# A change to a kernel

A Trainium2 kernel in Tile for eight cores. Each change is traced through the code before it is run; then its result is given, and at the end why.

## The inputs

From the reference program:

~~~python
D_MODEL = 1024
BATCH = 1
SEQ = 256
DEPTH = 2
N_A = DEPTH // 2
PLE_DIM = 256
NORM_EPS = 1e-6
L2_EPS = 1e-6
GDN_QK_HEADS = 8
GDN_V_HEADS = 16
GDN_HEAD_DIM = 128
GDN_CONV = 4
GDN_CHUNK = 64
GDN_QK_W = GDN_QK_HEADS * GDN_HEAD_DIM
GDN_V_W = GDN_V_HEADS * GDN_HEAD_DIM
GDN_CONV_W = 2 * GDN_QK_W + GDN_V_W
GDN_IN_W = GDN_CONV_W + GDN_V_W + 2 * GDN_V_HEADS
NSA_HEADS = 16
NSA_GROUPS = 4
NSA_HEAD_DIM = 64
NSA_REP = NSA_HEADS // NSA_GROUPS
CMP_BLOCK = 32
CMP_STRIDE = 16
CMP_HIDDEN = 256
SEL_BLOCK = 64
SEL_TOPK = 16
WINDOW = 512
Q_BLOCK = 128
FORCED_SCORE = 1e4
NSA_Q_W = NSA_HEADS * NSA_HEAD_DIM
NSA_QG_W = NSA_Q_W + 3 * NSA_HEADS
NSA_KV_W = 6 * NSA_GROUPS * NSA_HEAD_DIM
FFN_HIDDEN = ((8 * D_MODEL + 3 * 256 - 1) // (3 * 256)) * 256
kernel_name = "yoco_gdn_nsa_hybrid"
_drawn_inputs = setup_float32
def setup_float32(seed: int = 0) -> dict:
    key = jax.random.key(0)
    ks = jax.random.split(key, 24)
    f32 = jnp.float32
    n_b = DEPTH - N_A
    def nrm(k, shape, fan_in):
        return jax.random.normal(k, shape, f32) * (fan_in ** -0.5)
    def gain(k, shape):
        return 1.0 + 0.05 * jax.random.normal(k, shape, f32)
    dt = jnp.exp(jax.random.uniform(ks[10], (N_A, GDN_V_HEADS), f32, math.log(1e-3), math.log(1e-1)))
    return {
        "x": jax.random.normal(ks[0], (BATCH, SEQ, D_MODEL), f32),
        "p": jax.random.normal(ks[1], (DEPTH, BATCH, SEQ, PLE_DIM), f32),
        "mix_pre_norm": gain(ks[2], (DEPTH, D_MODEL)),
        "mix_post_norm": gain(ks[3], (DEPTH, D_MODEL)),
        "ffn_pre_norm": gain(ks[4], (DEPTH, D_MODEL)),
        "ffn_post_norm": gain(ks[5], (DEPTH, D_MODEL)),
        "gdn_w_in": nrm(ks[6], (N_A, D_MODEL, GDN_IN_W), D_MODEL),
        "gdn_conv_w": nrm(ks[7], (N_A, GDN_CONV, GDN_CONV_W), GDN_CONV),
        "gdn_a_log": jnp.log(jax.random.uniform(ks[8], (N_A, GDN_V_HEADS), f32, 1.0, 16.0)),
        "gdn_dt_bias": dt + jnp.log(-jnp.expm1(-dt)),
        "gdn_o_norm": gain(ks[9], (N_A, GDN_HEAD_DIM)),
        "gdn_w_out": nrm(ks[11], (N_A, GDN_V_W, D_MODEL), GDN_V_W),
        "kv_norm": gain(ks[12], (D_MODEL,)),
        "kv_w": nrm(ks[13], (D_MODEL, NSA_KV_W), D_MODEL),
        "cmp_pos": 0.1 * jax.random.normal(ks[14], (2, CMP_BLOCK, NSA_HEAD_DIM), f32),
        "cmp_w1": nrm(ks[15], (2, CMP_BLOCK * NSA_HEAD_DIM, CMP_HIDDEN), CMP_BLOCK * NSA_HEAD_DIM),
        "cmp_w2": nrm(ks[16], (2, CMP_HIDDEN, NSA_HEAD_DIM), CMP_HIDDEN),
        "nsa_w_qg": nrm(ks[17], (n_b, D_MODEL, NSA_QG_W), D_MODEL),
        "nsa_w_o": nrm(ks[18], (n_b, NSA_Q_W, D_MODEL), NSA_Q_W),
        "ffn_w_in": nrm(ks[19], (DEPTH, D_MODEL, 2 * FFN_HIDDEN), D_MODEL),
        "ffn_w_out": nrm(ks[20], (DEPTH, FFN_HIDDEN, D_MODEL), FFN_HIDDEN),
        "ple_w_in": nrm(ks[21], (DEPTH, PLE_DIM, D_MODEL), PLE_DIM),
        "ple_w_gate": nrm(ks[22], (DEPTH, D_MODEL, D_MODEL), D_MODEL),
    }
def setup_float32(seed=0):
    import zlib
    import numpy as np
    out = dict(_drawn_inputs(seed))
    spreads = {}
    factors = {}
    for name, (base, spread) in spreads.items():
        noise = np.random.default_rng([zlib.crc32(name.encode()), seed]).standard_normal(out[name].shape)
        drawn = base * np.exp(spread * noise) if base else spread * noise
        out[name] = __import__('jax').numpy.asarray(drawn.astype(out[name].dtype))
    for name, factor in factors.items():
        out[name] = (out[name] * factor).astype(out[name].dtype)
    return out
def setup_inputs():
    return {k: jnp.asarray(v).astype(jnp.bfloat16) for k, v in setup_float32(0).items()}
~~~

## The kernel

This version passes the check below. Parts that the changes do not touch are left out, as marked.

~~~python
import math
from concourse import mybir
import concourse.bass as bass
F32 = mybir.dt.float32
BF = mybir.dt.bfloat16
AF = mybir.ActivationFunctionType
OP = mybir.AluOpType
AX = mybir.AxisListType
EIGHT = ("core_a", "core_b", "hbm")
LNEXP = "natural_log_exp_and_others"
SILU = "silu_and_others"
NEG = -1.0e30
def input_shard_spec():
    return {
        "p": (None, None, EIGHT, None),
        "gdn_w_out": (None, EIGHT, None),
        "nsa_w_o": (None, EIGHT, None),
        "ffn_w_out": (None, EIGHT, None),
    }
def kernel(tc, ins, outs):
    nc = tc.nc
    out = outs[0]
# ... lines 23 to 28 left out
    ):
        def ps(name, dt=F32, tag="bank"):
            return PP.tile([128, 512 if dt == F32 else 1024], dt, name=name, tag=tag, bufs=5 if tag == "bank" else 1) if tag != "h2" else wbank
        def sb(shape, dt, name):
            return S.tile(shape, dt, name=name)
        def mm(o, l, r, start=True, stop=True):
            nc.tensor.matmul(o, lhsT=l, rhs=r, start=start, stop=stop)
        def tt(eng, o, a, b, op):
            eng.tensor_tensor(out=o, in0=a, in1=b, op=op)
        def ts(o, a, s1, op0, s2=None, op1=OP.bypass, eng=None):
            (eng or nc.vector).tensor_scalar(o, a, s1, s2, op0, op1)
        V, A, G, T = nc.vector, nc.scalar, nc.gpsimd, nc.tensor
        wsrc = S.tile([128, 512], BF, name="wsrc")
        V.memset(wsrc[:], 0.0)
        wbank = PP.tile([128, 512], F32, name="wbank", tag="wbank", bufs=1)
        def warm(n):
            for _ in range(n):
                mm(wbank[:], wsrc[:, 0:128], wsrc[:])
        def fill(n):
            for _ in range(n):
                mm(wbank[:, 0:256], wsrc[:, 0:128], wsrc[:, 0:256])
        def load(o, i):
            nc.sync.dma_start(out=o, in_=i)
        def gload(o, i):
            nc.gpsimd.dma_start(out=o, in_=i)
        x = ins["x"][0]
        x_sb = W.tile([128, 2, 1024], BF, name="x_sb", tag="xsb_hk")
        def aload(o, i):
            nc.scalar.dma_start(out=o, in_=i)
# ... lines 58 to 60 left out
        rowsG = W.tile([8, 128], BF, name="rowsG")
        rowsA = W.tile([8, 128], BF, name="rowsA")
        rowsV = W.tile([9, 128], BF, name="rowsV")
# ... lines 64 to 69 left out
        wba = W.tile([128, 8, 2, 2], BF, name="wba")
        wqkv = W.tile([128, 8, 512], BF, name="wqkv", tag="wqkv")
        wv, wq, wk = wqkv[:, :, 0:256], wqkv[:, :, 256:384], wqkv[:, :, 384:512]
        wz = W.tile([128, 8, 256], BF, name="wz", tag="wz")
# ... lines 74 to 82 left out
        wgo = W.tile([128, 2, 1024], BF, name="wgo")
        load(wgo[:], ins["gdn_w_out"][0].rearrange("(h p) n -> p h n", p=128))
        def ffn_in(i, k, tiles):
            fi = ins["ffn_w_in"][i].rearrange("(k p) n -> p k n", p=128)
            load(tiles[0][:, k : k + 4, :], fi[:, k : k + 4, bass.ds(pid * 352, 352)])
            load(tiles[1][:, k : k + 4, :], fi[:, k : k + 4, bass.ds(pid * 352 + 2816, 352)])
        def ffn_out(i):
            wo_ = W.tile([128, 3, 1024], BF, name=f"wfo{i}", tag="wfo")
            fo = ins["ffn_w_out"][i]
            load(wo_[:, 0:2, :], fo[0:256, :].rearrange("(t p) n -> p t n", p=128))
            load(wo_[0:96, 2, :], fo[256:352, :])
            return wo_
        def ffn_tiles(i):
            return W.tile([128, 8, 352], BF, name=f"wg{i}", tag="wg"), W.tile([128, 8, 352], BF, name=f"wu{i}", tag="wu")
        def load_ffn(i):
            tiles = ffn_tiles(i)
            for k in (0, 4):
                ffn_in(i, k, tiles)
            return tiles + (ffn_out(i),)
        def load_ple(i):
            pi_ = W.tile([128, 2, 1024], BF, name=f"wpi{i}", tag="wpi")
            load(pi_[:], ins["ple_w_in"][i].rearrange("(k p) n -> p k n", p=128))
            pg_ = W.tile([128, 8, 1024], BF, name=f"wpg{i}", tag="wpg")
            src = ins["ple_w_gate"][i].rearrange("(k p) n -> p k n", p=128)
            for k in range(0, 8, 2):
                load(pg_[:, k : k + 2, :], src[:, k : k + 2, :])
            return pi_, pg_
        qg = ins["nsa_w_qg"][0].rearrange("(k p) n -> p k n", p=128)
        wqg = W.tile([128, 8, 134], BF, name="wqg")
        load(wqg[:, :, 0:128], qg[:, :, bass.ds(pid * 128, 128)])
        load(wqg[:, :, 128:134], qg[:, :, bass.ds(pid * 6 + 1024, 6)])
        wkv = W.tile([128, 8, 6, 64], BF, name="wkv")
# ... lines 115 to 117 left out
        ffn_w = [load_ffn(0), None]
        ple_w = [load_ple(0), None]
        w1 = W.tile([128, 2, 16, 256], BF, name="w1")
        w2k = W.tile([128, 2, 2, 64], BF, name="w2k")
        w2v = W.tile([128, 2, 64], BF, name="w2v")
        wno = W.tile([128, 1024], BF, name="wno")
        def load_nsa(gate):
            V.tensor_copy(w1[0:1, 0, 0, 0:1], gate)
            for j in range(2):
                load(w1[:, j, :, :], ins["cmp_w1"][j].rearrange("(l p) n -> p l n", p=128))
            for j in range(2):
                load(w2k[:, :, j, :], ins["cmp_w2"][0].rearrange("(l p) n -> p l n", p=128))
            load(w2v[:], ins["cmp_w2"][1].rearrange("(l p) n -> p l n", p=128))
            load(wno[:], ins["nsa_w_o"][0])
        identf = sb([128, 128], F32, "identf")
        G.memset(identf[:], 1.0)
        G.affine_select(out=identf[:], in_=identf[:], pattern=[[1, 128]], compare_op=OP.is_equal, fill=0.0, base=0, channel_multiplier=-1)
        ident = sb([128, 128], BF, "ident")
        V.tensor_copy(ident[:], identf[:])
        U = sb([128, 128], BF, "U")
        G.memset(U[:], 1.0)
        G.affine_select(out=U[:], in_=U[:], pattern=[[1, 128]], compare_op=OP.is_ge, fill=0.0, base=0, channel_multiplier=-1)
        gload(rowsV[8:9, :], ins["gdn_o_norm"][:, :])
        ald = W.tile([128, 2, 2], BF, name="ald")
# ... lines 142 to 148 left out
        V.memset(ones_dv[:], 1.0 / 128)
        ones_d = sb([128, 128], BF, "ones_d")
        V.memset(ones_d[:], 1.0 / 1024)
        epst = sb([128, 1], F32, "epst")
        V.memset(epst[:], 1e-6)
        lndk = sb([128, 1], F32, "lndk")
        V.memset(lndk[:], -0.5 * math.log(128.0))
# ... lines 156 to 160 left out
        def lvl_half(s):
            return lvl[s][:].rearrange("p (b h r) -> p b h r", h=2, r=s)
# ... lines 163 to 165 left out
        G.affine_select(out=mstr[:], in_=mstr[:], pattern=[[1, 128]], compare_op=OP.is_gt, fill=NEG, base=0, channel_multiplier=-1)
        def masks(ss):
            for s in ss:
                nb = 64 // s
                mv = lvl_half(s)[:, :, 1, :]
                G.affine_select(out=mv, in_=mv, pattern=[[-2 * s, nb], [0, s]], compare_op=OP.is_ge, fill=0.0, base=0, channel_multiplier=1)
                G.affine_select(out=mv, in_=mv, pattern=[[2 * s, nb], [0, s]], compare_op=OP.is_ge, fill=0.0, base=s - 1, channel_multiplier=-1)
        masks((1,))
        rt = ps("rt", BF)
        warm(5)
        T.transpose(rt[:, 0:8], rowsG[:], ident[0:8, 0:8])
        g0 = sb([128, 8], F32, "g0")
        V.tensor_copy(g0[:], rt[:, 0:8])
        xT = S.tile([128, 8, 256], BF, name="xT", tag="sh0")
        ssx = sb([128, 2], F32, "ssx")
        junk = S.tile([128, 2, 1024], BF, name="xn", tag="diagP")
        rsx = sb([128, 2], F32, "rsx")
        for t in range(2):
            A.activation(junk[:, t, :], x_sb[:, t, :], AF.Square, accum_out=ssx[:, t : t + 1])
        A.activation(rsx[:], ssx[:], AF.Ln, bias=epst[:], scale=1.0 / 1024)
        A.activation(rsx[:], rsx[:], AF.Exp, scale=-0.5)
        for t in range(2):
# ... lines 188 to 200 left out
        onorm = colsA[:, 16:17]
        def gain(which, i):
            if which == 0:
                return cols[:, 0:8] if i else g0[:]
            b = 8 + 16 * (which - 1) + 8 * i
            return cols[:, b : b + 8]
        diag = S.tile([128, 4, 4, 128], BF, name="diag", tag="diagP")
        cbase = {0: (0, 1), 1: (4, 1), 2: (8, 2), 3: (9, 2)}
        def make_diag(tl, eng):
            b0, st_ = cbase[tl]
            c_ = colsA[:, b0 : b0 + 3 * st_ + 1 : st_]
            tt(eng, diag[:, tl], ident[:].unsqueeze(1).to_broadcast([128, 4, 128]), c_.unsqueeze(2).to_broadcast([128, 4, 128]), OP.mult)
        pc = S.tile([128, 4, 260], BF, name="pc", tag="sh1")
        V.memset(pc[:, :, 0:4], 0.0)
        silqk = S.tile([128, 2, 256], BF, name="silqk", tag="sh3")
        sqk = sb([128, 2, 256], BF, "sqk")
        silv = sb([128, 2, 256], BF, "silv")
        wsl = {0: (wq, 0), 1: (wk, 0), 2: (wv, 0), 3: (wv, 128)}
        def project(o, tl, k0=0, k1=8):
            w_, off = wsl[tl]
            for k in range(k0, k1):
                mm(o, w_[:, k, off : off + 128], xT[:, k, :], k == 0, k == 7)
        def scaled(tl, pj):
            tt(V, pc[:, tl, 4:260], pj, rB[:], OP.mult)
        def conv(o, tl):
            for j in range(4):
                mm(o, diag[:, tl, j, :], pc[:, tl, 1 + j : 257 + j], j == 0, j == 3)
        def sig_buf(name):
            return S.tile([128, 512], F32, name=name, tag="sig", bufs=2)
        def e_neg(o, src):
            A.activation(o, src, AF.Exp, scale=-1.0)
        def ln1(o):
            A.activation(o, o, AF.Ln, bias=one1[:])
# ... lines 234 to 264 left out
        V.scalar_tensor_tensor(out=ya[:], in0=yf, scalar=-1.0, in1=yf, op0=OP.mult, op1=OP.max)
# ... lines 266 to 270 left out
        rowsB = W.tile([96, 128], BF, name="rowsB")
# ... lines 272 to 283 left out
        V.scalar_tensor_tensor(out=sp[:].rearrange("p a b -> p (a b)"), in0=yf, scalar=0.0, in1=ya[:], op0=OP.max, op1=OP.add)
        gt = sb([128, 2, 2], F32, "gt")
        V.scalar_tensor_tensor(out=gt[:], in0=sp[:, 1, :].rearrange("p (t h) -> p t h", t=2), scalar=-1.0, in1=ea[:].unsqueeze(1).to_broadcast([128, 2, 2]), op0=OP.mult, op1=OP.mult)
# ... lines 287 to 290 left out
        def cumulated(o, i, stop):
            for j in range(2):
                mm(o, g2[:, j, i : i + 1].to_broadcast([128, 128]), U[:], False, stop and j == 1)
# ... lines 294 to 316 left out
        V.scalar_tensor_tensor(out=bias1[:], in0=gcum, scalar=-1.0, in1=sp[:, 0, :], op0=OP.mult, op1=OP.subtract)
# ... lines 318 to 323 left out
        rqk = S.tile([128, 512], F32, name="rqk", tag="rqk")
# ... lines 325 to 344 left out
        DX = S.tile([128, 4, 128], BF, name="DX", tag="sh2")
        E10 = sb([128, 2, 128], BF, "E10")
        AT = sb([128, 4, 128], BF, "AT")
        TT = [None, None]
        D = [None, None]
        def two(ap):
            return ap.unsqueeze(1).to_broadcast([128, 2, 128])
        levels = (2, 4, 8, 16, 32, 64)
        a0 = S.tile([128, 4, 128], BF, name="ATs", tag="ATs", bufs=3)
        tr = []
        for n in range(2):
            an = AT[:, 2 * n : 2 * n + 2, :]
            tt(V, an, two(gr[:, n * 128 : n * 128 + 128]), DTb[:, 2 * n : 2 * n + 2, :], OP.mult)
            ts_ = S.tile([128, 2, 128], BF, name=f"Y{n}f", tag=f"Yf{n}")
# ... lines 359 to 367 left out
            d_ = S.tile([128, 2, 128], BF, name=f"D{n}", tag=f"D{n}")
# ... lines 369 to 375 left out
        for n in range(2):
            TT[n] = S.tile([128, 2, 128], BF, name=f"DTr{n}", tag=f"DTr{n}")
# ... lines 378 to 381 left out
        def masked(L, eng):
            a_ = S.tile([128, 4, 128], BF, name="ATs", tag="ATs", bufs=3)
            tt(eng, a_[:], AT[:], lvl[levels[L]][:].unsqueeze(1).to_broadcast([128, 4, 128]), OP.mult)
            ATs[L] = a_
        masked(1, G)
        masked(2, G)
        def half(ap, s, e):
            return ap.rearrange("p h (b e r) -> p (h b) e r", e=2, r=s)[:, :, e, :]
        def compact(p_, s):
            return p_[:, 0:128].rearrange("p (c r) -> p c r", r=s)
# ... lines 392 to 399 left out
        def fold_keys(f0, f1):
            if f0 == 0:
                held["wkd"] = W.tile([128, 8, 2, 2, 64], BF, name="wkd", tag="wqkv")
            for i_, j in list(enumerate((2, 4, 0, 1)))[f0:f1]:
                tt(G, held["wkd"][:, :, i_ // 2, i_ % 2, :], wkv[:, :, j, :], kvg.unsqueeze(2).to_broadcast([128, 8, 64]), OP.mult)
        def fold_rest():
            held["wvv"] = wvv = W.tile([128, 8, 2, 64], BF, name="wvv", tag="wz")
            for i_, j in enumerate((3, 5)):
                tt(G, wvv[:, :, i_, :], wkv[:, :, j, :], kvg.unsqueeze(2).to_broadcast([128, 8, 64]), OP.mult)
            q8 = sb([128, 8], F32, "q8")
            G.tensor_scalar(q8[:], gain(0, 1), 0.125, 1.0, OP.mult, OP.mult)
            tt(G, wqg[:, :, 0:128], wqg[:, :, 0:128], q8[:].unsqueeze(2).to_broadcast([128, 8, 128]), OP.mult)
            tt(G, wqg[:, :, 128:134], wqg[:, :, 128:134], gain(0, 1).unsqueeze(2).to_broadcast([128, 8, 6]), OP.mult)
        zq = iter([(h, k) for h in range(2) for k in range(8)])
        def project_z_some(n):
            for _ in range(n):
                h, k = next(zq)
                mm(held["pz", h][:, 0:256], wz[:, k, h * 128 : h * 128 + 128], xT[:, k, :], k == 0, k == 7)
        def conv_part(o, tl, j0, j1):
            for j in range(j0, j1):
                mm(o, diag[:, tl, j, :], pc[:, tl, 1 + j : 257 + j], j == 0, j == 3)
        def tok_major(n):
            if n == 0:
                held["tkp"] = ps("tkp", BF, tag="h1")
            for h in range(2 if n < 2 else 0):
                o_ = (n * 2 + h) * 128
                T.transpose(held["tkp"][:, o_ : o_ + 128], silv[:, h, n * 128 : n * 128 + 128], ident[:])
            if n == 2:
                T.transpose(held["tkp"][:, 512:608], rowsB[:], ident[0:96, 0:96])
        def vtok_copy(n):
            A.copy(vtok[:, 2 * n : 2 * n + 2, :].rearrange("p a b -> p (a b)"), held["tkp"][:, 256 * n : 256 * n + 256])
        def pj0(k0, k1):
            if k0 == 0:
                held["pj0"] = ps("pj0", tag="h2")
            project(held["pj0"][:, 0:256], 0, k0, k1)
        def conv_q(j0, j1):
            if j0 == 0:
                held["cq"] = ps("cq", tag="h0")
            conv_part(held["cq"][:, 0:256], 0, j0, j1)
        def eq1():
            held["eq"] = sig_buf("eq")[:, 0:256]
            e_neg(held["eq"], held["cq"][:, 0:256])
        def silq():
            tt(V, silqk[:, 0, :], held["cq"][:, 0:256], held["eq"], OP.mult)
        def start_z0():
            held["pz", 0] = ps("pz0", tag="h2")
        def start_z1():
            held["pz", 1] = ps("pz1", tag="h1")
        def seq(*fs):
            def run():
                for f in fs:
                    f()
            return run
        def none():
            pass
        def zscale(h):
            tt(V, zs[:, h], held["pz", h][:, 0:256], rB[:], OP.mult)
        def ez(f, h):
            if "ez" not in held:
                held["ez"] = sig_buf("ez")
            e_ = held["ez"][:, h * 256 : h * 256 + 256]
            if f == 0:
                e_neg(e_, zg[:, h * 256 : h * 256 + 256])
            elif f == 1:
                ln1(e_)
            else:
                e_neg(e_, e_)
        def zscale(h):
            tt(V, zs[:, h], held["pz", h][:, 0:256], rB[:], OP.mult)
        def ez(f, h):
            if "ez" not in held:
                held["ez"] = sig_buf("ez")
            e_ = held["ez"][:, h * 256 : h * 256 + 256]
            if f == 0:
                e_neg(e_, zg[:, h * 256 : h * 256 + 256])
            elif f == 1:
                ln1(e_)
            else:
                e_neg(e_, e_)
        PE_A = {
# ... lines 480 to 486 left out
        PE_B = {
# ... lines 488 to 494 left out
        ACT_A = {
# ... lines 496 to 502 left out
        ACT_B = {
# ... lines 504 to 510 left out
        DVE_F = {
# ... lines 512 to 518 left out
        def norm_q():
            held["nq"] = nq = ps("nq", tag="h0")
            mm(nq[:, 0:256], ones[:], sqk[:, 0, :])
        def lv_p1(n, L):
            s = levels[L]
            p_ = ps("p1")
            for h in range(2):
                mm(p_[:, h * 64 : h * 64 + 64].rearrange("p (c r) -> p c r", r=s), ATs[L][:, 2 * n + h, :], half(D[n][:, h : h + 1, :], s, 0))
            y_ = S.tile([128, 128], BF, name=f"Y{n}", tag=f"Y{n}")
            V.tensor_copy(y_[:], p_[:, 0:128])
            held["Y", n] = y_
        def lv_p3(n, L):
            s = levels[L]
            p_ = ps("p3")
            mm(compact(p_, s), ident[:], half(D[n][:], s, 0), True, False)
            for h in range(2):
                mm(p_[:, h * 64 : h * 64 + 64], TT[n][:, h, :], held["Y", n][:, h * 64 : h * 64 + 64], False, h == 1)
            A.copy(half(D[n][:], s, 0), compact(p_, s))
        def lv_pT(n, L):
            s = levels[L]
            p_ = ps("pT")
            for h in range(2):
                mm(p_[:, h * 64 : h * 64 + 64].rearrange("p (c r) -> p c r", r=s), D[n][:, h, :], half(ident[:].unsqueeze(1), s, 1))
            (V.tensor_copy if n else A.copy)(half(TT[n][:], s, 1), compact(p_, s))
# ... lines 543 to 560 left out
        xo = W.tile([32, 1024], BF, name="xo")
        gload(xo[:], x[bass.ds(gpid * 32, 32), :])
        pr = W.tile([64, 256], BF, name="pr")
# ... lines 564 to 566 left out
        G.affine_select(out=cm[:, 128:256], in_=cm[:, 128:256], pattern=[[-1, 128]], compare_op=OP.is_ge, fill=NEG, base=0, channel_multiplier=1)
# ... lines 568 to 573 left out
        G.affine_select(out=cvalid[:], in_=cvalid[:], pattern=[[0, 1]], compare_op=OP.is_ge, fill=0.0, base=-31, channel_multiplier=1)
# ... lines 575 to 616 left out
        og = sb([128, 2, 256], BF, "og")
        ro = S.tile([128, 512], F32, name="ro", tag="rqk")
# ... lines 619 to 639 left out
        def xbuf(n, shape=(128, 8, 256)):
            return W.tile(list(shape), BF, name=n)
        rbuf = [xbuf(f"rx{i}") for i in range(7)]
        rout = W.tile([128, 8, 256], BF, name="rout")
        with tc.collective(replica_groups=[list(range(8))], shared_outs=[b[:] for b in rbuf] + [rout[:]], sems=16) as cc:
            rhalf = {i: [rbuf[i][:, 0:4, :].rearrange("p a f -> p (a f)").rearrange("p (s f) -> p s f", s=8), rbuf[i][:, 4:8, :].rearrange("p a f -> p (a f)").rearrange("p (s f) -> p s f", s=8)] for i in range(7)}
            hsem = {i: [cc.sems[i], cc.sems[8 + i]] for i in range(8)}
            def ag(i, sends, n=9):
                warm(n)
                for hf in range(2):
                    cc.wait_inc(hsem[i][hf], 16, acquire=[rhalf[i][hf]])
                return [rhalf[i][hf].rearrange("p r (k t) -> p r k t", k=4) for hf in range(2)]
            def chunk(nv, k):
                return nv[k // 4][:, :, k % 4, :]
            h0 = sb([128, 8, 32], F32, "h0")
            pT = sb([128, 2, 64], BF, "pT")
            def own_rows():
                xop = ps("xop", BF)
                for k in range(8):
                    T.transpose(xop[:, k * 32 : k * 32 + 32], xo[:, k * 128 : k * 128 + 128], ident[0:32, 0:32])
                A.copy(h0[:], xop[:, 0:256].rearrange("p (k c) -> p k c", k=8))
                pp_ = ps("ppT", BF)
                for k in range(2):
                    T.transpose(pp_[:, k * 64 : k * 64 + 64], pr[:, k * 128 : k * 128 + 128], ident[0:64, 0:64])
                A.copy(pT[:], pp_[:, 0:128].rearrange("p (k c) -> p k c", k=2))
            def out_proj(i, kparts, table=None, during=None):
                for hf in range(2):
                    send = S.tile([128, 8, 4, 32], BF, name=f"send{hf}", tag=f"send{hf}")
                    pos = [ps("po0"), ps("po1")]
                    order = [(j, c2) for j in range(len(kparts) - 1) for c2 in range(2)]
                    order += [(len(kparts) - 1, c2) for c2 in range(2)]
                    for j, c2 in order:
                        for c in range(2):
                            m = 4 * hf + 2 * c2 + c
                            w_, mv_ = kparts[j]
                            mm(pos[c2][:, c * 256 : c * 256 + 256], w_[:, m * 128 : m * 128 + 128], mv_, j == 0 and c == 0, j == len(kparts) - 1 and c == 1)
                    for c2 in range(2):
                        po = pos[c2]
                        dstv = send[:, :, 2 * c2 : 2 * c2 + 2, :].rearrange("p s c t -> p c s t")
                        srcv = po[:].rearrange("p (c s t) -> p c s t", c=2, s=8)
                        if c2 % 2:
                            A.copy(dstv, srcv)
                        else:
                            V.tensor_copy(dstv, srcv)
                    cc.remote_dma_broadcast_einops(rhalf[i][hf], send[:].rearrange("p s c t -> p s (c t)"), remote_sem=hsem[i][hf], rearrange="R P S F -> S P R F")
                if table is not None:
                    A.preload_act_table_set(table)
                if during is not None:
                    during()
                else:
                    warm(9)
                acc = ps("acc")
                for hf in range(2):
                    cc.wait_inc(hsem[i][hf], 16, acquire=[rhalf[i][hf]])
                    for j in range(8):
                        mm(acc[:, hf * 128 : hf * 128 + 128], ident[:], rhalf[i][hf][:, j, :], j == 0, j == 7)
                return acc
            def rstd_of(sq, name):
                st = ps("st")
                for k in range(8):
                    mm(st[:, 0:32], ones_d[:], sq[:, k * 32 : k * 32 + 32], k == 0, k == 7)
                r = S.tile([128, 32], F32, name=name, tag="rstd", bufs=4)
                A.activation(r[:], st[:, 0:32], AF.Ln, bias=epst[:])
                A.activation(r[:], r[:], AF.Exp, scale=-0.5)
                return r[:].unsqueeze(1).to_broadcast([128, 8, 32])
            def gb8(g):
                return g.unsqueeze(2).to_broadcast([128, 8, 32])
            def v3(ap):
                return ap.rearrange("p (k t) -> p k t", k=8)
            def post_norm(acc, g, name):
                sq = S.tile([128, 256], BF, name="sq", tag="sq", bufs=4)
                A.activation(sq[:], acc[:, 0:256], AF.Square)
                mg = S.tile([128, 8, 32], BF, name="mg", tag="mg", bufs=2)
                tt(V, mg[:], v3(acc[:, 0:256]), gb8(g), OP.mult)
                return mg, rstd_of(sq, name + "r")
            def add_scaled(mg, r, h, name):
                mr = S.tile([128, 8, 32], F32, name="mr", tag="mr", bufs=2)
                tt(V, mr[:], mg[:], r, OP.mult)
                hn = sb([128, 8, 32], F32, name)
                tt(V, hn[:], mr[:], h[:], OP.add)
                return hn
            def post_norm_add(acc, g, h, name):
                mg, r = post_norm(acc, g, name)
                warm(6)
                return add_scaled(mg, r, h, name)
            def pre_norm(i, h, g, name):
                sq = S.tile([128, 256], BF, name="sq", tag="sq", bufs=4)
                if g is None:
                    tt(V, sq[:], h[:].rearrange("p k t -> p (k t)"), h[:].rearrange("p k t -> p (k t)"), OP.mult)
                else:
                    A.activation(sq[:], h[:].rearrange("p k t -> p (k t)"), AF.Square)
                if g is not None:
                    hg = S.tile([128, 8, 32], F32, name="hg", tag="hg", bufs=2)
                    tt(V, hg[:], h[:], gb8(g), OP.mult)
                else:
                    hg = h
                r = rstd_of(sq, name + "r")
                for hf in range(2):
                    n_ = S.tile([128, 4, 32], BF, name=f"nsend{hf}", tag=f"nsend{hf}", bufs=2)
                    tt(V, n_[:], hg[:, 4 * hf : 4 * hf + 4, :], r[:, 0:4, :], OP.mult)
                    cc.remote_dma_broadcast_einops(rhalf[i][hf], n_[:].rearrange("p k t -> p (k t)"), remote_sem=hsem[i][hf], repeat="R P F -> S P R F")
            def ffn(i, ei, nT, during=None):
                wg_, wu_, wo_ = ffn_w[i]
                act = S.tile([128, 3, 256], BF, name="act", tag="act", bufs=2)
                pgs = [ps("pg") for m in range(3)]
                def inner(m, k0, k1):
                    sz = 128 if m < 2 else 96
                    for half, w_ in enumerate((wg_, wu_)):
                        for k in range(k0, k1):
                            mm(pgs[m][0:sz, half * 256 : half * 256 + 256].rearrange("p (r t) -> p r t", r=8), w_[:, k, m * 128 : m * 128 + sz], chunk(nT, k), half == 0 and k == 0, half == 1 and k == 7)
                inner(0, 0, 4)
                inner(1, 0, 4)
                for m in range(3):
                    sz = 128 if m < 2 else 96
                    pg = pgs[m]
                    inner(m, 4 if m < 2 else 0, 8)
                    sg = S.tile([128, 256], F32, name="sg", tag="sg", bufs=2)
                    A.activation(sg[0:sz, :], pg[0:sz, 0:256], AF.Silu)
                    tt(V, act[0:sz, m, :], pg[0:sz, 256:512], sg[0:sz, :], OP.mult)
                acc = out_proj(ei, [(wo_[0:(128 if m < 2 else 96), m, :], act[0:(128 if m < 2 else 96), m, :]) for m in range(3)], LNEXP, during)
                return acc
            ppT = [None, None]
            def make_ppT(i):
                pi_ = ple_w[i][0]
                pb = ps("ppb")
                for m in range(8):
                    for k in range(2):
                        mm(pb[:, m * 32 : m * 32 + 32], pi_[:, k, m * 128 : m * 128 + 128], pT[:, k, i * 32 : i * 32 + 32], k == 0, k == 1)
                pt_ = sb([128, 256], F32, f"ppT{i}")
                ts(pt_[:], pb[:, 0:256], 0.5, OP.mult)
                ppT[i] = pt_
            def gate_logits(i, src):
                pg_ = ple_w[i][1]
                pg = ps("plg")
                for m in range(8):
                    for k in range(8):
                        mm(pg[:, m * 32 : m * 32 + 32], pg_[:, k, m * 128 : m * 128 + 128], src[:, k, :], k == 0, k == 7)
                return pg
            z1 = [None, None]
            def ple_of_residual(i, hb):
                def run():
                    pg = gate_logits(i, hb)
                    z1[i] = S.tile([128, 256], F32, name=f"z1{i}", tag="z1")
                    A.copy(z1[i][:], pg[:, 0:256])
                return run
            def ffn_out_and_ple(i, acc, h, name, last=False, loads=None):
                mg, r = post_norm(acc, gain(3, i), name)
                if loads is not None:
                    loads(mg)
                z2 = gate_logits(i, mg)
                warm(9)
                A.preload_act_table_set(SILU)
                h2 = add_scaled(mg, r, h, name + "a")
                lg = S.tile([128, 8, 32], F32, name="lg", tag="lg")
                tt(V, lg[:], v3(z2[:, 0:256]), r, OP.mult)
                lgf = lg[:].rearrange("p k t -> p (k t)")
                tt(V, lgf, lgf, z1[i][:], OP.add)
                A.activation(lgf, lgf, AF.Tanh, scale=0.5)
                if not last:
                    A.preload_act_table_set(LNEXP)
                V.scalar_tensor_tensor(out=lgf, in0=lgf, scalar=1.0, in1=ppT[i][:], op0=OP.add, op1=OP.mult)
                h3 = sb([128, 8, 32], BF if last else F32, name)
                tt(V, h3[:], lg[:], h2[:], OP.add)
                return h3
            def bf_copy(h):
                hb = S.tile([128, 8, 32], BF, name="hb", tag="hb", bufs=2)
                G.tensor_copy(hb[:], h[:])
                return hb
            acc = out_proj(0, [(wgo[:, h, :], og[:, h, :]) for h in range(2)], during=lambda: (fold_keys(0, 2), own_rows()))
            h1 = post_norm_add(acc, gain(1, 0), h0, "h1")
            hb1 = bf_copy(h1)
            pre_norm(1, h1, gain(2, 0), "n1")
            A.preload_act_table_set(SILU)
            nT = ag(1, None)
            load_nsa(rhalf[1][1][0:1, 0, 0:1])
            fold_keys(2, 4)
            fold_rest()
            make_ppT(0)
            acc = ffn(0, 2, nT, during=ple_of_residual(0, hb1))
            ffn1 = ffn_tiles(1)
            def first_half(mg):
                V.tensor_copy(ffn1[0][0:1, 0, 0:1], mg[0:1, 0, 0:1])
                ffn_in(1, 0, ffn1)
            h3 = ffn_out_and_ple(0, acc, h1, "h3", loads=first_half)
            pre_norm(3, h3, None, "n3")
            raw = [S.tile([128, 289], BF, name=f"raw{j}", tag=f"raw{j}") for j in range(2)]
            for j in range(2):
                G.tensor_copy(raw[j][:, 257:289:2], cols[:, 64 + 16 * j : 80 + 16 * j])
            vt = S.tile([128, 2, 2, 64], BF, name="vt", tag="sh1")
            vct = sb([16, 64], BF, "vct")
            PTs = S.tile([128, 2, 2, 384], BF, name="PTs", tag="sh0")
            hT = ag(3, None)
            def r8(ap):
                return ap.rearrange("p (r t) -> p r t", r=8)
            hk = W.tile([128, 8, 256], BF, name="hk", tag="xsb_hk")
            for t in range(2):
                G.tensor_copy(hk[:, 4 * t : 4 * t + 4, :].rearrange("p k (r t) -> p r k t", r=8), hT[t])
            kb = S.tile([128, 256], BF, name="kb", tag="sh3")
            qb = [S.tile([128, 256], BF, name=f"qb{j}", tag=f"qb{j}") for j in range(2)]
            lo, hi = slice(0, 64), slice(64, 128)
            def kproject(o, i_, k0, k1):
                for k in range(k0, k1):
                    mm(r8(o[:, 0:256]), held["wkd"][:, k, i_].rearrange("p a b -> p (a b)"), chunk(hT, k), k == 0, k == 7)
            pq, pkr, pk2 = ps("pq"), ps("pkr"), ps("pk2")
            def qproject(k0, k1):
                for k in range(k0, k1):
                    mm(r8(pq[:, 0:256]), wqg[:, k, 0:128], chunk(hT, k), k == 0, k == 7)
            qproject(0, 4)
# ... lines 848 to 852 left out
            ffn_w[1] = ffn1 + (ffn_out(1),)
            ple_w[1] = load_ple(1)
            kproject(pkr, 1, 4, 8)
            sq_ = ps("sq_")
            mm(sq_[lo, 0:256], ident[hi, hi], qb[0][hi, :])
            mm(sq_[hi, 0:256], ident[lo, lo], qb[0][lo, :])
            A.copy(raw[0][lo, 1:257], pkr[lo, 0:256])
            V.tensor_copy(qb[1][:], sq_[:, 0:256])
# ... lines 861 to 879 left out
            pv = ps("pv", tag="h1")
            def values(t, k0, k1):
                for k in range(k0, k1):
                    lt = hk[:, k, t * 128 : t * 128 + 128]
                    mm(pv[:, t * 128 : t * 128 + 128], lt, held["wvv"][:, k].rearrange("p a b -> p (a b)"), k == 0, k == 7)
            nmx = sb([128, 2, 2, 3], F32, "nmx")
            sm = sb([128, 2, 2, 3], F32, "sm")
            P_ = S.tile([128, 2, 2, 2, 256], BF, name="P", tag="diagP")
# ... lines 888 to 891 left out
            def scores1(b):
                sc[b] = ps(f"sc1{b}")
                o_ = sc[b][:].rearrange("p (h k) -> p h k", h=2)
                for h in range(2):
                    mm(o_[:, h, :], qb[h != b][half_of[b], 128:256], kb[half_of[b], :], h == 0, False)
                mm(o_[:, :, 128:256], ident[:], cmb, False, True)
            def max1(b):
                V.tensor_reduce(out=nmx[:, :, 1, 1 + b], in_=sc[b][:].rearrange("p (h k) -> p h k", h=2), axis=AX.X, op=OP.max, negate=True)
            def spread1(h, b):
                A.activation(P_[:, h, 1, b, :], sc[b][:, h * 256 : h * 256 + 256], AF.Exp, bias=nmx[:, h, 1, 1 + b : 2 + b], accum_out=sm[:, h, 1, 1 + b : 2 + b])
            def scores0(b):
                o_ = sc0[b][:, 0:256].rearrange("p (h k) -> p h k", h=2)
                for h in range(2):
                    mm(o_[:, h, :], qb[h != b][half_of[b], 0:128], kb[half_of[b], 0:128], h == 0, False)
                mm(o_, ident[:], cmb, False, True)
            def max0(b):
                V.tensor_reduce(out=nmx[:, :, 0, 1 + b], in_=sc0[b][:, 0:256].rearrange("p (h k) -> p h k", h=2), axis=AX.X, op=OP.max, negate=True)
            def spread0(h, b):
                A.activation(P_[:, h, 0, b, 0:128], sc0[b][:, h * 128 : h * 128 + 128], AF.Exp, bias=nmx[:, h, 0, 1 + b : 2 + b], accum_out=sm[:, h, 0, 1 + b : 2 + b])
# ... lines 911 to 922 left out
            def cmp_hidden(j):
                hc = ps(f"hc{j}")
                for mt in range(2):
                    for l in range(16):
                        mm(hc[:, mt * 17 : mt * 17 + 17], w1[:, j, l, mt * 128 : mt * 128 + 128], raw[j][:, 1 + 2 * l : 2 * l + 258 : 16], l == 0, l == 15)
                return hc
            def hidden_in(j, hc):
                hcv = hc[:, 0:34].rearrange("p (a n) -> p a n", a=2)
                V.tensor_copy(posb[:, 2 * j : 2 * j + 2], hcv[:, :, 16])
                tt(V, hcb[:, 2 * j : 2 * j + 2], hcv[:, :, 0:15], posb[:, 2 * j : 2 * j + 2].unsqueeze(2).to_broadcast([128, 2, 15]), OP.add)
            def he_(j, f0=0, f1=3):
                e_ = he[:, 2 * j : 2 * j + 2]
                for f in range(f0, f1):
                    if f == 1:
                        ln1(e_)
                    else:
                        e_neg(e_, e_ if f else hcb[:, 2 * j : 2 * j + 2])
            def hs_out(j):
                tt(G if j else V, hs[:, 2 * j : 2 * j + 2], hcb[:, 2 * j : 2 * j + 2], he[:, 2 * j : 2 * j + 2], OP.mult)
# ... lines 942 to 979 left out
            def coefs(h, b):
                V.reciprocal(coef[:, h, :, b], sm[:, h, :, b])
                tt(V, coef[:, h, :, b], coef[:, h, :, b], gath[:, h, :, b], OP.mult)
            def dgc(h, t, b):
                dg = S.tile([128, 128], BF, name="dg", tag="dg", bufs=6)
                ts(dg[:], ident[:], coef[:, h, t, b : 1 + b], OP.mult)
                return dg
            def transposed(h, b):
                ptp[h, b - 1] = ps(f"ptp{h}{b}")
                for t in range(2):
                    dg = dgc(h, t, b)
                    p_ = ptp[h, b - 1]
                    mm(p_[:, t * 128 : t * 128 + 128], P_[:, h, t, b - 1, 0:128], dg[:])
                    if t:
                        mm(p_[:, 256:384], P_[:, h, t, b - 1, 128:256], dg[:])
            av = ps("av", tag="h0")
            def valued(h, b):
                o_ = av[half_of[h], 0:256]
                mm(o_, vt[:, 0, b, :], PTs[:, h, b, 0:256], b == 0, False)
                mm(av[half_of[h], 128:256], vt[:, 1, b, :], PTs[:, h, b, 256:384], False, False)
# ... lines 1000 to 1011 left out
            transposed(0, 2)
            coefs(1, slice(1, 3))
            A.copy(PTs[:, 0, 0, :], ptp[0, 0][:, 0:384])
            fill(3)
            transposed(1, 1)
            V.tensor_reduce(out=smc, in_=pcv, axis=AX.X, op=OP.add)
            V.reciprocal(smc, smc)
            tt(G, coef[:, :, :, 0], gath[:, :, :, 0], sm[:, :, :, 0], OP.mult)
            tt(G, pcv, pcv, coef[:].rearrange("p h t b -> p (h t) b")[:, :, 0:1].to_broadcast([128, 4, 15]), OP.mult)
            A.copy(PTs[:, 0, 1, :], ptp[0, 1][:, 0:384])
            ckv = ps("ckv", tag="h1")
# ... lines 1023 to 1032 left out
            for h in range(2):
                for t in range(2):
                    T.transpose(ptc[0:15, (2 * h + t) * 128 : (2 * h + t) * 128 + 128], Pc[:, h, t, 0:15], ident[:])
            A.copy(PTc[0:15].rearrange("p h t -> p (h t)"), ptc[0:15, 0:512])
            valued(1, 0)
            valued(1, 1)
            for h in range(2):
                mm(av[half_of[h], 0:256], vct[0:15, :], PTc[0:15, h, :], False, True)
            fill(2)
            oa = sb([128, 256], BF, "oa")
            V.tensor_copy(oa[:, 0:128], av[:, 0:128])
            A.copy(oa[:, 128:256], av[:, 128:256])
            warm(1)
            acc = out_proj(4, [(wno[:], oa[:])], during=lambda: (make_ppT(1), warm(1)))
            h4 = post_norm_add(acc, gain(1, 1), h3, "h4")
            hb4 = bf_copy(h4)
            pre_norm(5, h4, gain(2, 1), "n4")
            A.preload_act_table_set(SILU)
            nT = ag(5, None)
            acc = ffn(1, 6, nT, during=ple_of_residual(1, hb4))
            h6b = ffn_out_and_ple(1, acc, h4, "h6", last=True)
            for hf in range(2):
                po = ps("pout", BF)
                part = slice(64 * hf, 64 * hf + 64)
                for k in range(4 * hf, 4 * hf + 4):
                    q4 = 32 * (k // 2)
                    T.transpose(po[q4 : q4 + 32, (k % 2) * 128 : (k % 2) * 128 + 128], h6b[:, k, :], ident[:])
                so = sb([128, 256], BF, f"so{hf}")
                if hf:
                    A.copy(so[part, :], po[part, 0:256])
                else:
                    V.tensor_copy(so[part, :], po[part, 0:256])
                cc.remote_dma_broadcast_einops(rout[part], so[part], remote_sem=hsem[7][hf], repeat="R t f -> S t R f")
            for hf in range(2):
                cc.wait_inc(hsem[7][hf], 16, acquire=[rout[64 * hf : 64 * hf + 64]])
        ov = out[0].rearrange("(r t) (q f) -> q t r f", t=32, q=4)
        for q in range(4):
            (nc.scalar if q % 2 else nc.sync).dma_start(out=ov[q], in_=rout[32 * q : 32 * q + 32, :, :])
~~~

## The check

Each version is built for the chip and then run in the instruction-level simulator with its race detector on. The run must end, and the outputs must be finite and agree with the reference within bounds. A version can fail by a data race, a semaphore race, a deadlock, NaN or inf, wrong values, a read of memory that it has not written, or a refusal by the build. The simulator fills memory that was never written with NaN and refuses most reads of bytes that still belong to an earlier tile. Tile gives a tile its slot at its first write; tiles of one tag take their slots in the order in which the code first writes them, while other ready work may be reordered; a deadlock over slots is found when the kernel is built.

## Change 1, to the kernel above

~~~diff
--- before.py
+++ after.py
@@ -688,44 +688,49 @@
                     during()
                 else:
                     warm(9)
-                acc = ps("acc")
+                acc = [ps("acc0"), ps("acc1")]
                 for hf in range(2):
                     cc.wait_inc(hsem[i][hf], 16, acquire=[rhalf[i][hf]])
                     for j in range(8):
-                        mm(acc[:, hf * 128 : hf * 128 + 128], ident[:], rhalf[i][hf][:, j, :], j == 0, j == 7)
+                        mm(acc[hf][:, 0:128], ident[:], rhalf[i][hf][:, j, :], j == 0, j == 7)
                 return acc
             def rstd_of(sq, name):
                 st = ps("st")
                 for k in range(8):
                     mm(st[:, 0:32], ones_d[:], sq[:, k * 32 : k * 32 + 32], k == 0, k == 7)
+                ms = S.tile([128, 32], F32, name=name + "m", tag="ms", bufs=4)
+                V.tensor_copy(ms[:], st[:, 0:32])
                 r = S.tile([128, 32], F32, name=name, tag="rstd", bufs=4)
-                A.activation(r[:], st[:, 0:32], AF.Ln, bias=epst[:])
-                A.activation(r[:], r[:], AF.Exp, scale=-0.5)
+                ts(r[:], ms[:], 1e-6, OP.add, -0.5, OP.pow, eng=G)
                 return r[:].unsqueeze(1).to_broadcast([128, 8, 32])
             def gb8(g):
                 return g.unsqueeze(2).to_broadcast([128, 8, 32])
             def v3(ap):
                 return ap.rearrange("p (k t) -> p k t", k=8)
-            def post_norm(acc, g, name):
+            def post_norm(acc, g, name, between=None):
                 sq = S.tile([128, 256], BF, name="sq", tag="sq", bufs=4)
-                A.activation(sq[:], acc[:, 0:256], AF.Square)
                 mg = S.tile([128, 8, 32], BF, name="mg", tag="mg", bufs=2)
-                tt(V, mg[:], v3(acc[:, 0:256]), gb8(g), OP.mult)
+                for hf in range(2):
+                    A.activation(sq[:, 128 * hf : 128 * hf + 128], acc[hf][:, 0:128], AF.Square)
+                    tt(V, mg[:, 4 * hf : 4 * hf + 4, :], acc[hf][:, 0:128].rearrange("p (k t) -> p k t", k=4), g[:, 4 * hf : 4 * hf + 4].unsqueeze(2).to_broadcast([128, 4, 32]), OP.mult)
+                if between is not None:
+                    between(mg)
                 return mg, rstd_of(sq, name + "r")
-            def add_scaled(mg, r, h, name):
+            def add_scaled(mg, r, h, name, eng=V):
                 mr = S.tile([128, 8, 32], F32, name="mr", tag="mr", bufs=2)
-                tt(V, mr[:], mg[:], r, OP.mult)
+                tt(eng, mr[:], mg[:], r, OP.mult)
                 hn = sb([128, 8, 32], F32, name)
-                tt(V, hn[:], mr[:], h[:], OP.add)
+                tt(eng, hn[:], mr[:], h[:], OP.add)
                 return hn
             def post_norm_add(acc, g, h, name):
                 mg, r = post_norm(acc, g, name)
-                warm(6)
+                warm(4)
                 return add_scaled(mg, r, h, name)
             def pre_norm(i, h, g, name):
                 sq = S.tile([128, 256], BF, name="sq", tag="sq", bufs=4)
                 if g is None:
-                    tt(V, sq[:], h[:].rearrange("p k t -> p (k t)"), h[:].rearrange("p k t -> p (k t)"), OP.mult)
+                    for hf in range(2):
+                        A.activation(sq[:, 128 * hf : 128 * hf + 128], h[:, 4 * hf : 4 * hf + 4, :].rearrange("p k t -> p (k t)"), AF.Square)
                 else:
                     A.activation(sq[:], h[:].rearrange("p k t -> p (k t)"), AF.Square)
                 if g is not None:
@@ -756,7 +761,7 @@
                     sg = S.tile([128, 256], F32, name="sg", tag="sg", bufs=2)
                     A.activation(sg[0:sz, :], pg[0:sz, 0:256], AF.Silu)
                     tt(V, act[0:sz, m, :], pg[0:sz, 256:512], sg[0:sz, :], OP.mult)
-                acc = out_proj(ei, [(wo_[0:(128 if m < 2 else 96), m, :], act[0:(128 if m < 2 else 96), m, :]) for m in range(3)], LNEXP, during)
+                acc = out_proj(ei, [(wo_[0:(128 if m < 2 else 96), m, :], act[0:(128 if m < 2 else 96), m, :]) for m in range(3)], None, during)
                 return acc
             ppT = [None, None]
             def make_ppT(i):
@@ -782,39 +787,47 @@
                     z1[i] = S.tile([128, 256], F32, name=f"z1{i}", tag="z1")
                     A.copy(z1[i][:], pg[:, 0:256])
                 return run
-            def ffn_out_and_ple(i, acc, h, name, last=False, loads=None):
-                mg, r = post_norm(acc, gain(3, i), name)
+            def ffn_out_and_ple(i, acc, h, name, last=False, loads=None, half_done=None):
+                zb = [ps("plgA"), ps("plgB")]
+                pg_ = ple_w[i][1]
+                def logits(mg, k0, k1):
+                    for m in range(8):
+                        for k in range(k0, k1):
+                            mm(zb[m // 4][:, m % 4 * 32 : m % 4 * 32 + 32], pg_[:, k, m * 128 : m * 128 + 128], mg[:, k, :], m % 4 == 0 and k == 0, m % 4 == 3 and k == 7)
+                mg, r = post_norm(acc, gain(3, i), name, between=lambda m_: logits(m_, 0, 4))
                 if loads is not None:
                     loads(mg)
-                z2 = gate_logits(i, mg)
-                warm(9)
-                A.preload_act_table_set(SILU)
-                h2 = add_scaled(mg, r, h, name + "a")
+                logits(mg, 4, 8)
+                warm(4)
+                h2 = add_scaled(mg, r, h, name + "a", G)
                 lg = S.tile([128, 8, 32], F32, name="lg", tag="lg")
-                tt(V, lg[:], v3(z2[:, 0:256]), r, OP.mult)
-                lgf = lg[:].rearrange("p k t -> p (k t)")
-                tt(V, lgf, lgf, z1[i][:], OP.add)
-                A.activation(lgf, lgf, AF.Tanh, scale=0.5)
-                if not last:
-                    A.preload_act_table_set(LNEXP)
-                V.scalar_tensor_tensor(out=lgf, in0=lgf, scalar=1.0, in1=ppT[i][:], op0=OP.add, op1=OP.mult)
                 h3 = sb([128, 8, 32], BF if last else F32, name)
-                tt(V, h3[:], lg[:], h2[:], OP.add)
+                hs2 = [slice(4 * hf, 4 * hf + 4) for hf in range(2)]
+                cs2 = [slice(128 * hf, 128 * hf + 128) for hf in range(2)]
+                lf = [lg[:, hs2[hf], :].rearrange("p k t -> p (k t)") for hf in range(2)]
+                for hf in range(2):
+                    tt(V, lg[:, hs2[hf], :], zb[hf][:, 0:128].rearrange("p (k t) -> p k t", k=4), r[:, 0:4, :], OP.mult)
+                    tt(V, lf[hf], lf[hf], z1[i][:, cs2[hf]], OP.add)
+                    A.activation(lf[hf], lf[hf], AF.Tanh, scale=0.5)
+                for hf in range(2):
+                    V.scalar_tensor_tensor(out=lf[hf], in0=lf[hf], scalar=1.0, in1=ppT[i][:, cs2[hf]], op0=OP.add, op1=OP.mult)
+                    tt(V, h3[:, hs2[hf], :], lg[:, hs2[hf], :], h2[:, hs2[hf], :], OP.add)
+                    if half_done is not None:
+                        half_done(hf, h3)
                 return h3
             def bf_copy(h):
                 hb = S.tile([128, 8, 32], BF, name="hb", tag="hb", bufs=2)
                 G.tensor_copy(hb[:], h[:])
                 return hb
-            acc = out_proj(0, [(wgo[:, h, :], og[:, h, :]) for h in range(2)], during=lambda: (fold_keys(0, 2), own_rows()))
+            acc = out_proj(0, [(wgo[:, h, :], og[:, h, :]) for h in range(2)], SILU, during=lambda: (fold_keys(0, 1), own_rows()))
             h1 = post_norm_add(acc, gain(1, 0), h0, "h1")
             hb1 = bf_copy(h1)
             pre_norm(1, h1, gain(2, 0), "n1")
-            A.preload_act_table_set(SILU)
-            nT = ag(1, None)
+            make_ppT(0)
+            nT = ag(1, None, 8)
             load_nsa(rhalf[1][1][0:1, 0, 0:1])
-            fold_keys(2, 4)
+            fold_keys(1, 4)
             fold_rest()
-            make_ppT(0)
             acc = ffn(0, 2, nT, during=ple_of_residual(0, hb1))
             ffn1 = ffn_tiles(1)
             def first_half(mg):
@@ -822,6 +835,7 @@
                 ffn_in(1, 0, ffn1)
             h3 = ffn_out_and_ple(0, acc, h1, "h3", loads=first_half)
             pre_norm(3, h3, None, "n3")
+            A.preload_act_table_set(LNEXP)
             raw = [S.tile([128, 289], BF, name=f"raw{j}", tag=f"raw{j}") for j in range(2)]
             for j in range(2):
                 G.tensor_copy(raw[j][:, 257:289:2], cols[:, 64 + 16 * j : 80 + 16 * j])
@@ -1043,15 +1057,13 @@
             V.tensor_copy(oa[:, 0:128], av[:, 0:128])
             A.copy(oa[:, 128:256], av[:, 128:256])
             warm(1)
-            acc = out_proj(4, [(wno[:], oa[:])], during=lambda: (make_ppT(1), warm(1)))
+            acc = out_proj(4, [(wno[:], oa[:])], SILU, during=lambda: (make_ppT(1), warm(1)))
             h4 = post_norm_add(acc, gain(1, 1), h3, "h4")
             hb4 = bf_copy(h4)
             pre_norm(5, h4, gain(2, 1), "n4")
-            A.preload_act_table_set(SILU)
             nT = ag(5, None)
             acc = ffn(1, 6, nT, during=ple_of_residual(1, hb4))
-            h6b = ffn_out_and_ple(1, acc, h4, "h6", last=True)
-            for hf in range(2):
+            def out_half(hf, h6b):
                 po = ps("pout", BF)
                 part = slice(64 * hf, 64 * hf + 64)
                 for k in range(4 * hf, 4 * hf + 4):
@@ -1059,12 +1071,13 @@
                     T.transpose(po[q4 : q4 + 32, (k % 2) * 128 : (k % 2) * 128 + 128], h6b[:, k, :], ident[:])
                 so = sb([128, 256], BF, f"so{hf}")
                 if hf:
+                    V.tensor_copy(so[part, :], po[part, 0:256])
+                else:
                     A.copy(so[part, :], po[part, 0:256])
-                else:
-                    V.tensor_copy(so[part, :], po[part, 0:256])
                 cc.remote_dma_broadcast_einops(rout[part], so[part], remote_sem=hsem[7][hf], repeat="R t f -> S t R f")
+            ffn_out_and_ple(1, acc, h4, "h6", last=True, half_done=out_half)
             for hf in range(2):
                 cc.wait_inc(hsem[7][hf], 16, acquire=[rout[64 * hf : 64 * hf + 64]])
         ov = out[0].rearrange("(r t) (q f) -> q t r f", t=32, q=4)
-        for q in range(4):
-            (nc.scalar if q % 2 else nc.sync).dma_start(out=ov[q], in_=rout[32 * q : 32 * q + 32, :, :])
+        for hf in range(2):
+            nc.sync.dma_start(out=ov[2 * hf : 2 * hf + 2], in_=rout[64 * hf : 64 * hf + 64, :, :])
~~~

### Trace

Step 1. Hunks in order.
- `out_proj`: `acc` becomes two PSUM tiles of tag `bank` (`acc0`, `acc1`), each filled in columns 0:128.
- `rstd_of`: a new SBUF tile `ms` (tag `ms`, bufs=4, [128,32] F32); Ln and Exp are replaced by one GpSimd `tensor_scalar` with add then pow.
- `post_norm`: per-half Square and multiply, plus a `between` hook. `add_scaled` takes an engine. `pre_norm` with no gain squares on ACT by halves.
- `ffn`: table argument None.
- `ffn_out_and_ple`: two banks `plgA`, `plgB`; split logits; per-half tail; `half_done` hook.
- Call sites: SILU preloads move into `out_proj`, the `fold_keys` split becomes 0:1 and 1:4, `make_ppT(0)` comes earlier, and LNEXP is preloaded after `pre_norm(3…)`.
- Output: `out_half` is called from inside; two 64-partition DMAs replace four 32-partition ones.

Step 2. `acc` as a list: does any caller still slice it as a tile? `post_norm` reads `acc[hf][:, 0:128]`, `post_norm_add` only forwards, and `ffn` returns it. `ffn_out_and_ple` hands it to `post_norm`. The mapping holds: before, hf=1 sat at columns 128:256, which is k=4..7 of the `(k t)` view; now `acc[1]` goes to `mg[:, 4:8, :]` and `sq[:, 128:256]`, with gain `g[:, 4:8]`. In `rstd_of`, `sq[:, k*32:…]` for k=0..7 spans both halves, both written. Each `acc[hf]` is one group, start at j=0 and stop at j=7, in its own bank. Shapes and values agree.

Step 3. Can five `bank` slots run out? `bufs=5 if tag == "bank"`. In `ffn`: `pg` three, then `po0`, `po1` make five. `pg` tiles are drained by the Silu and the multiply, which feed `act`; the later `po` pair takes slots freed by those reads. `during` writes one `plg`, freed by `A.copy(z1…)`. Then `acc0`, `acc1`, first written in order. Next first writes: `plgA` (m=0), `plgB` (m=4) inside `between`, then `st` in `rstd_of`. Live at that point are at most acc0, acc1, plgA, plgB, st, which is five. The accs are freed by Square and multiply, neither of which depends on plg or st. `st` is freed by `V.tensor_copy(ms…)`. The plg pair needs `r`, hence `st`, and `st` needs no plg release. Even `zb` being made by `tile()` before `post_norm` is harmless, because the slot comes at first write.

In the last layer, `pout` for hf=0 follows with accs and st already drained, and for hf=1 another. No tile in the chain waits on a later one, so no cycle over slots appears here.

Step 4. `logits` flags. Start is `m % 4 == 0 and k == 0`. First call (k 0..3): m=0,k=0 clears bank A's bits and overwrites columns 0:32; m=1,k=0 lacks start and writes columns 32:64 with clear bits, so it overwrites. m=4,k=0 does the same for bank B. Second call (k 4..7): all bits are set, so everything adds; m=3,k=7 and m=7,k=7 carry stop. The Trainium skill (PSUM page) states that a start clears the bits of the whole bank, and that groups in disjoint columns work when only the first issued has it. Nothing restarts either bank between the calls: `st` is a third bank. The sums are complete before DVE reads.

A PE write to `zb[1]` beside a DVE read of `zb[0]` touches two different banks, so no collision arises there.

Step 5. `ts(r[:], ms[:], 1e-6, OP.add, -0.5, OP.pow, eng=G)` expands to `tensor_scalar(r, ms, 1e-6, -0.5, add, pow)`. Is it legal on GpSimd? Its input is SBUF `ms`, copied from PSUM by DVE first, which obeys the rule that GpSimd never touches PSUM. The result is (mean+1e-6)^-0.5, equal to exp(-0.5·ln(mean+eps)). The mean is a nonnegative sum of squares, so there is no NaN. The Trainium skill does not say whether GpSimd carries pow; that stays a modest open risk. `ms` has bufs=4 and each use dies at once; it adds 512 bytes per partition.

Step 6. `add_scaled(…, G)`: `mg` bf16, `r` F32, `h` F32, output F32, all SBUF. `r` comes from GpSimd, same partitions, and Tile orders it. `mr` rotates through 2. In `post_norm_add` the default V remains, and V is bound before the function definition. These operands are acceptable.

Step 7. Tail for one half. hf=0: `lg[:, 0:4]` = zb[0]·`r[:, 0:4]`, then `z1[i][:, 0:128]` added, Tanh, then hf=1. `r` is broadcast over k, so `r[:, 0:4, :]` serves both halves. The second loop writes `h3[:, 0:4]` from lg and `h2[:, 0:4]`, and `ppT[i][:, 0:128]`. `h2` is written whole by GpSimd earlier. `z1[i]` is set by `during` in `ffn`. `ppT[0]` is made by `make_ppT(0)` before `ag(1…)`, reading `pT`, which `own_rows` filled during `out_proj(0)`; `ppT[1]` is made during `out_proj(4)`. All are written before being read.

Step 8. Tables: Square and Tanh now run after SILU, and `pre_norm(3)` Squares precede the LNEXP preload. A wrong guess about set contents costs a load: the ScalarE page says a compiler pass puts a load before each activation needing one. Ln and Exp are gone from this tail. Values do not change.

Step 9. `fold_keys(0, 1)` creates `held["wkd"]` since f0 is 0 and fills i_=0; `fold_keys(1, 4)` fills 1, 2, 3. Readers such as `kproject` come after `ag(3…)`. Every block is covered once. The GpSimd order is h1 copy then folding, as the code stands; none of it waits on a later product.

Step 10. `out_half(0, h3)`: transposes k=0..3 read `h6b[:, 0:4]`, just written; they land at q4 = 0, 0, 32, 32, so partitions 0:64. The copy reads `po[0:64, 0:256]`, columns (k%2)·128, all filled. hf=1 gives q4 = 64, 64, 96, 96 and `part` 64:128. The sender uses `hsem[7][hf]` once per half, and the wait of 16 per half is unchanged. `so0` and `so1` are separate tiles, and each copy merely swaps engine. Sends simply start earlier; rout is used only here.

Step 11. Final DMA: `ov` is [4,32,8,256]; `ov[2*hf : 2*hf+2]` is [2,32,8,256], against `rout[64*hf : …]` of [64,8,256]. The ranks differ. Counts are 2·32·8·256 = 131072 and 64·8·256 = 131072. Walk order: q·32+t matches the partition, then r, then f, so data lands right. Would the builder refuse it? The DMA page speaks of each side's slowest dimension separately and picks k dividing both, here 2 of 2 and 64; it also reports DRAM copies with the two sides split differently. The SBUF side steps partitions in dim 0 only. Descriptors are 512-byte runs, 512 per half over two engines, far below 65,535. Whether a shape check exists is not shown, so this is the main remaining doubt.

Step 12. Weighing: no race, deadlock or unwritten read was found. The riskiest accesses are the unequal-rank output DMA, closed for order and count by `ov = out[0].rearrange("(r t) (q f) -> q t r f", t=32, q=4)`, and the GpSimd pow, which reads only `ms`. Both would appear as a build refusal if at all. The split logits are closed by `m % 4 == 0 and k == 0`. The forecast is that the version is expected to pass.

Verdict before the run: it passes the check (chance of passing: 83 in 100).

### Result

The version was refused by the build.

~~~text
AssertionError: tensor_scalar on nc.gpsimd: op0=add and op1=pow must each be one of bypass, add, subtract, mult, max, min, is_equal, is_gt, is_ge, is_le, is_lt, the Pool engine's TENSOR_SCALAR op set (neuron-cc: NCC_IXCG966 "Instruction engine check failed (Pool)"; a bit-vector op pair is a Vector-engine-only form there, NCC_IBIR766). not_equal and the bit-vector ops run on nc.vector.tensor_scalar; divide, pow, mod and abs_max on neither engine's tensor_scalar
~~~

## Trying a fix

Step 5 left this open: its `eng=G` call passes op0=add and op1=pow to nc.gpsimd's tensor_scalar, and pow is outside the Pool set in NCC_IXCG966. The message excludes pow on vector too, so a mere engine swap fails; ScalarE's Ln and Exp, reading `ms`, supply the same (ms + 1e-6)^-0.5 instead.

~~~diff
--- before.py
+++ after.py
@@ -702,5 +702,6 @@
                 V.tensor_copy(ms[:], st[:, 0:32])
                 r = S.tile([128, 32], F32, name=name, tag="rstd", bufs=4)
-                ts(r[:], ms[:], 1e-6, OP.add, -0.5, OP.pow, eng=G)
+                A.activation(r[:], ms[:], AF.Ln, bias=epst[:])
+                A.activation(r[:], r[:], AF.Exp, scale=-0.5)
                 return r[:].unsqueeze(1).to_broadcast([128, 8, 32])
             def gb8(g):
~~~

Both activations have the form that the passing kernel used, and `epst` holds 1e-6, so `r` keeps its value. `ms` still frees `st` early and no tile is added. Ln and Exp now run after SILU preloads, so correct values rely on table loads placed before them. The hidden risk is the output DMA, whose `ov` side has four dims against three on `rout`; a rank check could refuse it. Chance of passing: 73 in 100.

The patched version was refused by the build.

~~~text
ValueError: Unable to balance aps with more than 3 dims for APs out and rout_805 with shapes [2, 32, 8, 256] and [64, 8, 1, 256]; aps [[256, 2], [1024, 32], [32768, 8], [1, 256]] and [[2048, 64], [256, 8], [1, 1], [1, 256]]
Generated at kernel.py:1084
ant_traceback:   File "test.py", line 546, in test_kernel
_ret = kernel(tc, ins, outs)
File "kernel.py", line 1084, in kernel
nc.sync.dma_start(out=ov[2 * hf : 2 * hf + 2], in_=rout[64 * hf : 64 * hf + 64, :, :])
I-2058:  SP DMACopy wait:S[DMAHW1_88]>=96 wait:S[DMAHOSTGEN0_88]>=16 wait:S[DMAHOSTGEN3_88]>=64 wait:S[collective_7_88]>=16 out=[sym_ap(out)] in=[sym_ap(rout_805)] queue=qSPDynamicHW mode=Copy oob_is_err=True cce_op=AluOpType.bypass single_packet=False ant_dge_precooked=False  update:S[DMAHW1_88]+=16 layer=timed_kernel
~~~

### A second try, on top of the first

The pow refusal is gone, and a fault that it hid now shows, the rank mismatch that step 11 doubted. The message names the final DMA at line 1084. `out` has the pattern [256, 2], [1024, 32], [32768, 8], [1, 256] for q, t, r and f. q and t cannot merge, since 32 steps of 1024 give 32768, not 256; so four dims remain. `rout_805` walks 64 partitions in one dim of step 2048, and the message prints that side with four dims too, above the limit of 3. The change set this off by taking two values of q per DMA. A repair has to issue one DMA per q, which drops that dim and leaves t, r and f, each side 32 by 8 by 256.

~~~diff
--- before.py
+++ after.py
@@ -1081,4 +1081,4 @@
                 cc.wait_inc(hsem[7][hf], 16, acquire=[rout[64 * hf : 64 * hf + 64]])
         ov = out[0].rearrange("(r t) (q f) -> q t r f", t=32, q=4)
-        for hf in range(2):
-            nc.sync.dma_start(out=ov[2 * hf : 2 * hf + 2], in_=rout[64 * hf : 64 * hf + 64, :, :])
+        for q in range(4):
+            (nc.scalar if q % 2 else nc.sync).dma_start(out=ov[q], in_=rout[32 * q : 32 * q + 32, :, :])
~~~

Each DMA now pairs [32, 8, 256] with [32, 8, 256], the form that passed before the change. Blocks q = 0, 1 lie in the first acquired half of `rout` and q = 2, 3 in the second, so each one waits for its own count. All four cover `out` once. Left over is a fault that only the run can show: one in the order of the split tail. Chance of passing: 82 in 100.

The patched version passed the check.

The build accepts this version and the simulated run agrees with the reference; it was not run on a chip. Both refused forms are gone, so the patch cures the faults. It gives up `rstd_of` on GpSimd without Ln and Exp, and the pairing of output DMAs. `ms` stays as a copy that the original Ln, reading `st`, did not need. No run tested any other hunk alone. The second try says that a repair "has to issue one DMA per q"; the limit alone does not force that, since one DMA per value of r and half would leave q, t and f, also three dims. That form was not run.

## Why change 1 failed

The first refusal rests on the rule in the build's message: each op of a `tensor_scalar` on GpSimd comes from a listed set. Before the change, `rstd_of` was protected because it took Ln and Exp on ScalarE and asked no `tensor_scalar` for a power.

The second refusal rests on the limit in the other message: after the dims of both sides are matched, a DMA may keep no more than three. Equal element counts and equal walk order do not lower that number. The second try calls this fault "the rank mismatch", but the message prints both sides with four dims and objects to there being more than three. Before the change, each output DMA took one q, and both sides were already three-dimensional with the same shape.

On a chip. The build refuses this version, so no program exists and nothing reaches a chip.

The trace in hindsight. Step 5 found the right line and asked the right question, "Is it legal on GpSimd?", then left it as "a modest open risk". It checked memory placement, the value and NaN, none of which shows that the op exists. The printed code offered a warning: the other printed GpSimd `tensor_scalar`, for `q8`, uses only `OP.mult, OP.mult`, and no other printed line uses pow on any engine. That does not prove the refusal, but the form had no precedent there.

Step 12 repeated the gap by offering that the pow "reads only `ms`", which settles where the operand lies and not whether the op exists.

Step 11 rightly called the output DMA the main remaining doubt, and its count of 131072 on each side is right. It asked only about a shape check, though, and did not count the dims left once both sides are cut alike. The first try met that refusal, and the patched version passes with one DMA per q. With two doubts that could each stop the build, 83 in 100 was too high.

Step 9 misstates the GpSimd order as "h1 copy then folding": `fold_keys(0, 1)` is written inside the `during` of `out_proj(0, ...)`, before the `h1` copy. The refusals do not turn on this.

To carry over. When a change writes arithmetic as a `tensor_scalar` or moves one to another engine, check each of its two ops against the op set of the engine it runs on; a legal memory and a correct value do not show that the op exists there. When it joins several DMAs into one, or otherwise reshapes a side of a DMA, count the dims that remain after both sides are split alike, as well as the elements.
